# A change to a kernel

A Trainium2 kernel in Tile for eight cores. Each change is traced through the code before it is run; then its result is given, and at the end why.

## The inputs

From the reference program:

~~~python
D_MODEL = 1024
BATCH = 1
SEQ = 512
DEPTH = 1
PLE_DIM = 256
N_ATT_HEADS = 8
ATT_HEAD_DIM = 64
ATT_WIDTH = N_ATT_HEADS * ATT_HEAD_DIM
KV_RANK = 128
N_IDX_HEADS = 8
IDX_HEAD_DIM = 64
TOPK_MAX = 256
Q_BLOCK = 128
D_CONV = 512
CONV_GROUPS = 8
CONV_K = 3
D_FF = 2816
FFN_CONV_K = 3
N_BRANCHES = 2
LN_EPS = 1e-5
DEEPNORM_ALPHA = (2.0 * DEPTH) ** 0.25
DEEPNORM_BETA = (8.0 * DEPTH) ** -0.25
IN_SPLITS = (ATT_WIDTH, KV_RANK, N_IDX_HEADS * IDX_HEAD_DIM, IDX_HEAD_DIM, N_IDX_HEADS,
             D_CONV, D_CONV, D_CONV, D_MODEL, D_MODEL)
IN_WIDTH = sum(IN_SPLITS)
kernel_name = "hybrid_dsa_shortconv_convffn_deepnorm_ple"
~~~

The reference program's inputs, by name, type and shape, before any split over the cores:

~~~text
x: bfloat16 [1, 512, 1024]
p: bfloat16 [1, 1, 512, 256]
ln_emb_g: bfloat16 [1024]
ln_emb_b: bfloat16 [1024]
w_in: bfloat16 [1, 1024, 4808]
b_gate: bfloat16 [1, 2, 1024]
kv_norm_g: bfloat16 [1, 128]
w_uk: bfloat16 [1, 8, 128, 64]
w_uv: bfloat16 [1, 8, 128, 64]
k_idx_ln_g: bfloat16 [1, 64]
k_idx_ln_b: bfloat16 [1, 64]
mix_conv_w: bfloat16 [1, 3, 512]
mix_conv_b: bfloat16 [1, 512]
w_br_att: bfloat16 [1, 512, 1024]
w_br_conv: bfloat16 [1, 512, 1024]
w_o: bfloat16 [1, 1024, 1024]
ln1_g: bfloat16 [1, 1024]
ln1_b: bfloat16 [1, 1024]
w_ffn_up: bfloat16 [1, 1024, 5632]
ffn_conv_w: bfloat16 [1, 3, 5632]
ffn_conv_b: bfloat16 [1, 5632]
w_ffn_down: bfloat16 [1, 2816, 1024]
w_ple_gate: bfloat16 [1, 1024, 1024]
b_ple_gate: bfloat16 [1, 1024]
w_ple: bfloat16 [1, 256, 1024]
ln2_g: bfloat16 [1, 1024]
ln2_b: bfloat16 [1, 1024]
~~~

## The kernel

This version passes the check below. Parts that the changes do not touch are left out, as marked.

~~~python
import numpy as np
import ml_dtypes
from concourse import mybir
import concourse.bass as bass
from concourse.libnrt import PhysicalAddress
from concourse.replica_groups import get_dma_mask_from_physical, logical_to_physical_core_id
BF = mybir.dt.bfloat16
F32 = mybir.dt.float32
FH = mybir.dt.float16
ACTF = mybir.ActivationFunctionType
OP = mybir.AluOpType
AX = mybir.AxisListType
D = 1024
ALPHA = 2.0 ** 0.25
EPS = 1e-5
NEG = -1e30
RG = [list(range(8))]
def input_shard_spec():
    tok = ("core_a", "core_b", "hbm")
    return {
        "x": (None, tok, None),
        "p": (None, None, tok, None),
    }
def kernel(tc, ins, outs):
# ... lines 25 to 36 left out
    with tc.sbuf_pool(name="sb", bufs=1) as sb, tc.sbuf_pool(name="wk", bufs=2) as wk, \
            tc.psum_pool(name="ps", bufs=4) as psb, tc.psum_pool(name="pss", bufs=3) as pss, \
            tc.psum_pool(name="pst", bufs=1) as pst:
        def big(name):
            return psb.tile([128, 512], F32, name=name, tag="big")
        def small(name, shape=(128, 512), dt=F32):
            return pss.tile(list(shape), dt, name=name, tag="small")
        def tpt(name, shape, dt=BF):
            return pst.tile(list(shape), dt, name=name, tag="tp")
        def ld(o, i):
            return sp.dma_start(out=o, in_=i)
        H0 = sb.tile([128, 8, 512], FH, name="H0")
        KK = sb.tile([128, 8, 128], FH, name="KK")
        CC = sb.tile([128, 8, 64], FH, name="CC")
        GA = sb.tile([128, 8, 2, 64], BF, name="GA")
        CY = sb.tile([64, 8, 64], BF, name="CY")
        H1 = [sb.tile([128, 8, 256], BF, name=f"H1{j}") for j in range(2)]
        E = [sb.tile([128, 8, 256], BF, name=f"E{j}") for j in range(2)]
        OG = [sb.tile([64, 8, w], BF, name=f"OG{j}") for j, w in enumerate((256, 256, 512))]
        with tc.collective(replica_groups=RG,
                           shared_outs=[t[:] for t in (H0, KK, CC, GA, CY, H1[0], H1[1], E[0], E[1], *OG)], sems=12) as cc, \
                tc.manual_schedule():
            sems = list(cc.sems)
            def gather(dst, src):
                s = sems.pop(0)
                inc = cc.remote_dma_broadcast_einops(dst[:], src, remote_sem=s, repeat="R p f -> S p R f")
                cc.wait_inc(s, inc, acquire=[dst[:]])
            def a2a(dst, src):
                s = sems.pop(0)
                inc = cc.remote_dma_broadcast_einops(dst, src, remote_sem=s, rearrange="R P S F -> S P R F")
                cc.wait_inc(s, inc, acquire=[dst])
            idf = sb.tile([128, 256], F32, name="idf")
            dve.memset(idf[:], 0.0)
            ib = sb.tile([128, 128], BF, name="ib")
            for c, base in ((0, 0), (128, 64), (128, -64)):
                pool.affine_select(out=idf[:, c:c + 128], in_=idf[:, c:c + 128], pattern=[[-1, 128]],
                                   compare_op=OP.not_equal, fill=1.0, base=base, channel_multiplier=1)
            wz = sb.tile([128, 512], BF, name="wz")
            dve.memset(wz[:], 0.0)
            half = sb.tile([128, 2], F32, name="half")
            dve.memset(half[:, 0:1], -0.5)
            dve.memset(half[:, 1:2], 0.5)
            def power(o, i, n, e):
                pool.tensor_tensor(out=o, in0=i, in1=half[0:n, e:e + 1], op=OP.pow)
            r8 = lambda v: v.rearrange("(k p) -> k p", p=128)
            row = lambda v: v.rearrange("(o d) -> o d", o=1)
            x_sb = sb.tile([64, D], BF, name="x_sb")
            ld(x_sb[:], ins["x"][0])
            PRa = sb.tile([16, 128], BF, name="PRa")
            act.dma_start(out=PRa[0:8, :], in_=r8(ins["ln_emb_g"][:]))
            ld(PRa[8:16, :], r8(ins["ln_emb_b"][:]))
            gbr = sb.tile([2, D], BF, name="gbr", tag="T5")
            wkq = sb.tile([128, 8, 712], BF, name="wkq", tag="WA")
# ... lines 90 to 93 left out
            PRb = sb.tile([32, 128], BF, name="PRb")
# ... lines 95 to 101 left out
            mk_sb = sb.tile([128, 256], BF, name="mk_sb")
            ld(mk_sb[:], c_mk[bass.ds(pid, 1)].rearrange("o p s -> (o p) s"))
            warm = sb.tile([128, 1], F32, name="warm")
            dve.memset(warm[:], 0.0)
            act.activation(out=warm[:], in_=warm[:], func=ACTF.Tanh)
            def keep_warm(n, alloc):
                d = alloc("wm") if n else None
                for _ in range(n):
                    pe.matmul(d[:], wz[:, 0:128], wz[:], start=True, stop=True)
            tpw = lambda name: tpt(name, [128, 512], F32)
            keep_warm(4, big)
            onec = sb.tile([128, 2], BF, name="onec")
            dve.memset(onec[:, 0:1], 1.0 / 1024.0)
            dve.memset(onec[:, 1:2], -1.0 / 1024.0)
            oner = sb.tile([1, 64], BF, name="oner")
            dve.memset(oner[:], 1.0)
            onef = sb.tile([64, 128], F32, name="onef")
            dve.memset(onef[:], 1.0)
            DL = sb.tile([65, 2, 64], FH, name="DL")
            dve.memset(DL[64:65, 0, :], 0.0)
            dve.memset(DL[64:65, 1, :], 1.0)
            INF = 3.0e38
            srt = sb.tile([128, 129], F32, name="srt")
            mn = sb.tile([128, 130], F32, name="mn")
            dve.memset(mn[:, 129:130], NEG * 0.1)
            dve.memset(srt[:, 0:1], INF)
            PQ = sb.tile([64, 128], BF, name="PQ")
            dve.memset(PQ[:], 0.0)
            PF = sb.tile([32, 352], BF, name="PF")
            dve.memset(PF[:], 0.0)
            qh = sb.tile([128, 4, 128], BF, name="qh")
            ql = sb.tile([128, 4, 128], BF, name="ql")
            dve.memset(qh[:], 0.0)
            dve.memset(ql[:], 0.0)
            qaT = sb.tile([128, 4, 128], FH, name="qaT")
            dve.memset(qaT[:], 0.0)
            cu = wk.tile([64, 514], FH, name="cu", tag="gu")
            pool.memset(cu[:, 0:2], 0.0)
            idh = sb.tile([128, 128], FH, name="idh")
            I2 = sb.tile([128, 64], BF, name="I2")
            dup = sb.tile([128, 2, 128], BF, name="dup")
# ... lines 143 to 145 left out
            st = sb.tile([64, 2, 6], F32, name="st")
# ... lines 147 to 153 left out
            PV = sb.tile([128, 16], F32, name="PV")
            act.copy(PV[:], tp[:])
            GBc = sb.tile([128, 8, 2], BF, name="GBc")
            act.copy(GBc[:], PV[:].rearrange("p (a k) -> p k a", a=2))
            xg = sb.tile([128, 8, 64], F32, name="xg", tag="T1")
            xh = sb.tile([128, 8, 64], BF, name="xh", tag="LNb")
            xl = sb.tile([128, 8, 64], BF, name="xl", tag="LNs")
# ... lines 161 to 163 left out
            mv = sb.tile([64, 2], F32, name="mv")
            dve.bn_aggr(out=mv[:], in_=st[:].rearrange("p a b -> p (a b)"))
            S2 = sb.tile([64, 2], F32, name="S2")
            v2 = sb.tile([64, 1], F32, name="v2")
            rs0 = sb.tile([64, 1], F32, name="rs0")
# ... lines 169 to 175 left out
            GB = sb.tile([2, 72], F32, name="GB")
# ... lines 177 to 184 left out
            R2 = sb.tile([2, 64], F32, name="R2")
            R2b = sb.tile([2, 2, 64], BF, name="R2b")
# ... lines 187 to 193 left out
            PVb = sb.tile([128, 32], F32, name="PVb")
# ... lines 195 to 199 left out
            dgr = sb.tile([64, 64], F32, name="dgr")
            dve.tensor_scalar(out=dgr[:], in0=idf[0:64, 0:64], scalar1=rs0[:], scalar2=None, op0=OP.mult)
            mvv = sb.tile([64, 2], F32, name="mvv")
            st2 = sb.tile([64, 6], F32, name="st2")
# ... lines 204 to 206 left out
            rs2 = sb.tile([64, 1], F32, name="rs2")
# ... lines 208 to 212 left out
            rv = sb.tile([64, 1], F32, name="rv")
# ... lines 214 to 218 left out
            h0y = sb.tile([128, 8, 64], F32, name="h0y", tag="T2")
            h0f = sb.tile([128, 8, 64], F32, name="h0f", tag="HF")
            h0T = sb.tile([128, 8, 64], FH, name="h0T")
            yh = sb.tile([128, 8, 64], BF, name="yh")
            yl = sb.tile([128, 8, 64], BF, name="yl", tag="T3")
# ... lines 224 to 226 left out
            kn = sb.tile([64, 2, 64], F32, name="kn")
            dve.tensor_scalar(out=kn[:], in0=pk[:, 0:64].unsqueeze(1).to_broadcast([64, 2, 64]),
                              scalar1=mvv[:, 0:1], scalar2=rs2[:], op0=OP.subtract, op1=OP.mult)
            pqs = [small("pq", (128, 2, 64)) for _ in range(2)]
            def q_mm(q, t, ks):
                for k in ks:
                    pe.matmul(pqs[t // 2][:, t % 2, :], wkq[:, k, 128 + 128 * t:256 + 128 * t], (yh, yl)[q][:, k, :],
                              start=(q + t % 2 + k == 0), stop=(q == 1 and t % 2 == 1 and k == 7))
            def q_evac(j):
                s2 = slice(2 * j, 2 * j + 2)
                for h in range(2):
                    a, z = 64 * h, 64 * h + 64
                    act.copy(qh[a:z, s2, a:z], pqs[j][a:z])
                for h in range(2):
                    a, z = 64 * h, 64 * h + 64
                    dve.tensor_tensor(out=ql[a:z, s2, a:z], in0=pqs[j][a:z], in1=qh[a:z, s2, a:z], op=OP.subtract)
            def yl_part(j):
                dve.tensor_tensor(out=yl[:, K4[j]], in0=h0y[:, K4[j]], in1=yh[:, K4[j]], op=OP.subtract)
            for t in (0, 1):
                q_mm(0, t, range(4))
            tpk = big("tpk")
            pe.transpose(tpk[:, 0:64], kn[:].rearrange("p a b -> p (a b)"), idf[0:64, 0:64])
            for t in (2, 3):
                q_mm(0, t, range(4))
            yl_part(0)
            kc = sb.tile([128, 2, 64], FH, name="kc")
            kf = sb.tile([128, 64], F32, name="kf")
            dve.tensor_scalar(out=kf[:], in0=tpk[:, 0:64], scalar1=col(0), scalar2=col(1), op0=OP.mult, op1=OP.add)
            dve.tensor_copy(kc[:, 0, :], kf[:])
            klast = dve.tensor_tensor(out=kc[:, 1, :], in0=kf[:], in1=kc[:, 0, :], op=OP.subtract)
            gather(KK, kc[:].rearrange("p a t -> p (a t)"))
            kTs = (KK[:, :, 0:64], KK[:, :, 64:128])
            cTa = CC[:]
            yl_part(1)
            RSb = sb.tile([128, 64], F32, name="RSb")
            act.copy(RSb[:], prb[:, 0:64])
            rsw = sb.tile([128, 1], F32, name="rsw")
            act.activation(out=rsw[:], in_=prb[:, 64:65], func=ACTF.Copy, scale=float(8 ** -0.5 * 64 ** -0.5))
            for j in range(2):
                dve.tensor_tensor(out=h0f[:, K4[j]], in0=h0y[:, K4[j]], in1=RSb[:].unsqueeze(1).to_broadcast([128, 4, 64]), op=OP.mult)
                act.copy(h0T[:, K4[j]], h0f[:, K4[j]])
            gather(H0, h0T[:].rearrange("p k t -> p (k t)"))
            for t in range(4):
                q_mm(0, t, range(4, 8))
            pw = big("pw")
            for j in range(16):
                pe.matmul(pw[64:128, 0:8], xs[j // 8][:, j % 8, :], wkq[:, j % 8, 704:712], start=(j == 0), stop=False)
            pe.matmul(pw[64:128, 0:8], R2[:], GB[:, 64:72], start=False, stop=True)
            for t in range(4):
                q_mm(1, t, range(8))
                if t % 2:
                    q_evac(t // 2)
            dve.tensor_tensor(out=I2[:], in0=ib[:, 0:64], in1=ib[:, 64:128], op=OP.add)
            wsel = sb.tile([128, 4], F32, name="wsel")
            dve.tensor_scalar(out=wsel[0:64, :], in0=pk[:, 64:72].rearrange("p (a b) -> p a b", b=2)[:, :, 0],
                              scalar1=rsw[0:64], scalar2=None, op0=OP.mult)
            dve.tensor_scalar(out=wsel[64:128, :], in0=pw[64:128, 0:8].rearrange("p (a b) -> p a b", b=2)[:, :, 1],
                              scalar1=rsw[64:128], scalar2=None, op0=OP.mult)
            held = [klast]
            def ldh(o, i):
                d = sp.dma_start(out=o, in_=i)
                if held:
                    tc.add_manual_dep(d.ins, held.pop().ins.name,
                                      mybir.DependencyInfo(mybir.DependencyClass.Sync, mybir.DependencyReason.DATA),
                                      reason="exchange first")
            wgt = sb.tile([128, 2, 8, 128], BF, name="wgt")
            wcx = sb.tile([128, 8, 2, 64], BF, name="wcx")
            wcb = sb.tile([128, 8, 64], BF, name="wcb")
            wuk = sb.tile([128, 8, 64], BF, name="wuk")
            wuv = sb.tile([128, 8, 64], BF, name="wuv")
# ... lines 297 to 303 left out
            wqa = sb.tile([128, 8, 512], BF, name="wqa", tag="WB")
# ... lines 305 to 312 left out
            p_sb = sb.tile([64, 256], BF, name="p_sb")
            ld(p_sb[:], ins["p"][0, 0])
            wpl = sb.tile([128, 2, D], BF, name="wpl")
            ld(wpl[:], ins["w_ple"][0].rearrange("(k p) c -> p k c", p=128))
            wbc = sb.tile([64, 8, D], BF, name="wbc", tag="WC")
# ... lines 318 to 320 left out
            Df = sb.tile([128, 4, 64], F32, name="Df")
            Dh = sb.tile([128, 4, 64], BF, name="Dh")
            Dl = sb.tile([128, 4, 64], BF, name="Dl")
            pool.tensor_tensor(out=Df[:], in0=I2[:].unsqueeze(1).to_broadcast([128, 4, 64]),
                               in1=wsel[:].unsqueeze(2).to_broadcast([128, 4, 64]), op=OP.mult)
            pool.tensor_copy(Dh[:], Df[:])
            pool.tensor_tensor(out=Dl[:], in0=Df[:], in1=Dh[:], op=OP.subtract)
            pool.tensor_copy(idh[:], idf[:, 0:128])
            for h in range(2):
                for j in range(2):
                    pool.tensor_copy(dup[:, h, 64 * j:64 * j + 64], ib[:, 64 * h:64 * h + 64])
            rh = sb.tile([128, 4, 512], BF, name="rh", tag="T5")
            rw = sb.tile([128, 4, 512], BF, name="rw", tag="T6")
            psc = small("psc", (128, 256))
            def raw(t):
                pr = big("pr")
                pe.matmul(pr[:], qh[:, t, :], kTs[0], start=True, stop=False)
                pe.matmul(pr[:], qh[:, t, :], kTs[1], start=False, stop=False)
                pe.matmul(pr[:], ql[:, t, :], kTs[0], start=False, stop=True)
                act.activation(out=rh[:, t, :], in_=pr[:], func=ACTF.Relu)
                dve.scalar_tensor_tensor(out=rw[:, t, :], in0=pr[:], scalar=0.0, in1=rh[:, t, :], op0=OP.max, op1=OP.subtract)
            def hsum(t, lo):
                for h in range(2):
                    o = psc[64 * h:64 * h + 64, :]
                    c = slice(256 * h, 256 * h + 256)
                    if lo:
                        pe.matmul(o, Dh[:, t, :], rw[:, t, c], start=False, stop=(t == 3))
                    else:
                        pe.matmul(o, Dh[:, t, :], rh[:, t, c], start=False, stop=False)
                        pe.matmul(o, Dl[:, t, :], rh[:, t, c], start=False, stop=False)
            for h in range(2):
                pe.matmul(psc[64 * h:64 * h + 64, :], ib[:, 64 * h:64 * h + 64], mk_sb[:], start=True, stop=False)
            for t in range(4):
                raw(t)
            for t in range(4):
                hsum(t, 0)
                if t:
                    hsum(t - 1, 1)
            hsum(3, 1)
            pkc = tpt("pkc", [64, 128], F32)
            for k in range(8):
                pe.matmul(pkc[:], h0T[:, k, :], wkq[:, k, 0:128], start=(k == 0), stop=(k == 7))
            sqj = sb.tile([64, 128], BF, name="sqj")
            ms = sb.tile([64, 1], F32, name="ms")
            act.activation(out=sqj[:], in_=pkc[:], func=ACTF.Square, scale=128.0 ** -0.5, accum_out=ms[:])
            mse = sb.tile([64, 1], F32, name="mse")
            pool.tensor_scalar(out=mse[:], in0=ms[:], scalar1=EPS, scalar2=None, op0=OP.add)
            rc = sb.tile([64, 1], F32, name="rc")
            power(rc[:], mse[:], 64, 0)
            cn = sb.tile([64, 128], FH, name="cn")
            act.activation(out=cn[:], in_=pkc[:], func=ACTF.Copy, scale=rc[:])
            tpc = tpt("tpc", [128, 64], FH)
            pe.transpose(tpc[:], cn[:], idh[0:64, 0:64])
            cc_ = sb.tile([128, 64], FH, name="ccT")
            act.copy(cc_[:], tpc[:])
            gather(CC, cc_[:])
            sc = sb.tile([128, 256], F32, name="sc")
            cur = psc
            for r in range(16):
                dve.max(out=srt[:, 1 + 8 * r:9 + 8 * r], in_=cur[:])
                if r < 15:
                    nxt = wk.tile([128, 256], F32, name="nxt")
                    dve.match_replace(out=nxt[:], in_to_replace=srt[:, 1 + 8 * r:9 + 8 * r], in_values=cur[:], imm_value=-INF)
                    cur = nxt
                if r == 0:
                    act.copy(sc[:], psc[:])
            pcx, pcb = big("pcx"), big("pcb")
            for k in range(8):
                pe.matmul(pcx[:], wcx[:, k].rearrange("p a c -> p (a c)"), H0[:, :, 64 * k:64 * k + 64],
                          start=(k == 0), stop=(k == 7))
            cvc = wk.tile([64, 512], F32, name="cvc", tag="ua0")
            act.copy(cvc[:], pcx[0:64, :])
            cvx = wk.tile([64, 512], F32, name="cvx", tag="ua1")
            act.copy(cvx[:], pcx[64:128, :])
            pool.tensor_tensor(out=cu[:, 2:514], in0=cvc[:], in1=cvx[:], op=OP.mult)
            PW = sb.tile([128, 64], F32, name="PW")
            PC = sb.tile([128, 3, 32], F32, name="PC")
            tp = small("tpPQ", (128, 64), BF)
            pe.transpose(tp[:], PQ[:], ib[0:64, 0:64])
            act.copy(PW[:], tp[:])
            hb = sb.tile([128, 2], F32, name="hb")
            act.activation(out=hb[:], in_=PW[:, 40:42], func=ACTF.Copy, scale=0.5)
            dgc = sb.tile([64, 3, 64], FH, name="dgc")
            for j in range(3):
                act.activation(out=dgc[:, j, :], in_=idf[0:64, 0:64], func=ACTF.Copy, scale=PW[0:64, 42 + j:43 + j])
            for k in range(8):
                pe.matmul(pcb[0:64, :], wcb[:, k, :], H0[:, :, 64 * k:64 * k + 64], start=(k == 0), stop=(k == 7))
            cvb = wk.tile([64, 512], F32, name="cvb", tag="sg")
            act.copy(cvb[:], pcb[0:64, :])
            pqa = small("pqa", (128, 4, 64))
            for t in range(4):
                for k in range(8):
                    pe.matmul(pqa[:, t, :], wqa[:, k, 128 * t:128 * t + 128], h0T[:, k, :], start=(k == 0), stop=(k == 7))
            act.copy(qaT[0:64, :, 0:64], pqa[0:64])
            act.copy(qaT[64:128, :, 64:128], pqa[64:128])
            wukT = sb.tile([128, 4, 128], BF, name="wukT")
            tp = tpt("tpuk", [128, 4, 128])
# ... lines 418 to 420 left out
            gsc = sb.tile([128, 1], F32, name="gsc")
            act.activation(out=gsc[:], in_=col(2), func=ACTF.Copy, scale=0.125)
            gs = sb.tile([128, 8, 2, 64], BF, name="gs")
            def gate(j, ks=range(8), pg=None):
                pg = pg or small("pg")
                for k in ks:
                    pe.matmul(pg[:], wgt[:, j, k, :], H0[:, :, 64 * k:64 * k + 64], start=(k == 0), stop=(k == 7))
                return pg
            def gate_act(j, pg):
                gt = wk.tile([128, 512], BF, name="gt")
                act.activation(out=gt[:], in_=pg[:], func=ACTF.Tanh, scale=0.5, bias=hb[:, j:j + 1])
                pool.tensor_scalar(out=gs[:, :, j, :], in0=gt[:].rearrange("p (s t) -> p s t", s=8),
                                   scalar1=0.5, scalar2=0.5, op0=OP.mult, op1=OP.add)
# ... lines 434 to 436 left out
            ca = wk.tile([64, 512], F32, name="ca", tag="ua0")
            act.activation(out=ca[:], in_=pcv[0:64, :], func=ACTF.Identity, bias=PW[0:64, 45:46])
            cy = sb.tile([64, 512], BF, name="cy")
# ... lines 440 to 442 left out
            wba = sb.tile([128, 4, D], BF, name="wba", tag="WD")
# ... lines 444 to 446 left out
            wo = sb.tile([128, 8, D], BF, name="wo")
# ... lines 448 to 456 left out
            qlT = sb.tile([128, 512], FH, name="qlT")
            act.activation(out=qlT[:], in_=pql[:].rearrange("p h q -> p (h q)"), func=ACTF.Copy, scale=gsc[:])
            gate_act(0, pg0)
            cN = sb.tile([128, 4, 128], FH, name="cN")
# ... lines 461 to 471 left out
            GL = sb.tile([65, D], BF, name="GL")
            ld(GL[0:64, :], ins["ln1_g"][:].to_broadcast([64, D]))
            ld(GL[64:65, :], ins["ln1_b"][:])
            bpg = sb.tile([1, D], BF, name="bpg")
            ld(bpg[:], ins["b_ple_gate"][:])
            wup = sb.tile([128, 2, 8, 352], BF, name="wup", tag="WA")
# ... lines 478 to 482 left out
            wdn = sb.tile([128, 3, D], BF, name="wdn", tag="WB")
# ... lines 484 to 486 left out
            wpg = sb.tile([128, 8, D], BF, name="wpg", tag="WC")
# ... lines 488 to 493 left out
            pTs = sb.tile([128, 2, 64], BF, name="pTs")
# ... lines 495 to 509 left out
            thr = sb.tile([128, 1], F32, name="thr")
            dve.tensor_reduce(out=thr[:], in_=mn[:], axis=AX.X, op=OP.max)
            mb = sb.tile([128, 256], BF, name="mb")
            dve.tensor_scalar(out=mb[:], in0=sc[:], scalar1=thr[:], scalar2=NEG, op0=OP.is_lt, op1=OP.mult)
            PT = sb.tile([128, 4, 512], FH, name="PT", tag="T5")
            pos = {}
            olT = sb.tile([128, 8, 64], BF, name="olT")
            pats = {}
            atT = sb.tile([128, 4, 64], BF, name="atT")
            nms, exs, sms, dgs = [], [], [], []
            def att_max(t):
                for h in range(2):
                    pe.matmul(pls[t][:, 256 * h:256 * h + 256], dup[:, h, :], mb[:], start=False, stop=(h == 1))
                nm = sb.tile([128, 1], F32, name=f"nm{t}")
                dve.tensor_reduce(out=nm[:], in_=pls[t][:], axis=AX.X, op=OP.max, negate=True)
                ex = sb.tile([128, 512], FH, name=f"ex{t}")
                sm = sb.tile([128, 1], F32, name=f"sm{t}")
                act.activation(out=ex[:], in_=pls[t][:], func=ACTF.Exp, bias=nm[:], accum_out=sm[:])
                exs.append(ex)
                sms.append(sm)
            def att_recip(t, eng):
                ri = sb.tile([128, 1], F32, name=f"ri{t}")
                dve.reciprocal(out=ri[:], in_=sms[t][:])
                dg = sb.tile([128, 128], FH, name=f"dg{t}")
                eng.tensor_scalar(out=dg[:], in0=ib[:], scalar1=ri[:], scalar2=1.0, op0=OP.mult, op1=OP.mult)
                dgs.append(dg)
            def att_pp(t, eng):
                pp = big("pp")
                for c in range(4):
                    pe.matmul(pp[:, 128 * c:128 * c + 128], exs[t][:, 128 * c:128 * c + 128], dgs[t][:], start=True, stop=True)
                if eng is act:
                    act.copy(PT[:, t, :], pp[:])
                else:
                    dve.tensor_copy(PT[:, t, :], pp[:])
            def att_out(t):
                if t % 2 == 0:
                    pos[t // 2] = big("po")
                po = pos[t // 2]
                q = 128 * (t % 2)
                for c in range(4):
                    pe.matmul(po[:, q:q + 128], cN[:, c, :], PT[:, t, 128 * c:128 * c + 128],
                              start=(c == 0), stop=(c == 3))
            def att_val(j):
                o = olT[:, 4 * j:4 * j + 4, :].rearrange("p h q -> p (h q)")
                if j == 0:
                    act.activation(out=o, in_=pos[j][:, 0:256], func=ACTF.Copy, scale=col(2))
                else:
                    dve.tensor_scalar(out=o, in0=pos[j][:, 0:256], scalar1=col(2), scalar2=None, op0=OP.mult)
                pats[j] = small("pat", (128, 2, 64))
            def att_val_mm(j):
                for h in range(4 * j, 4 * j + 4):
                    q0 = 64 * (h % 2)
                    pe.matmul(pats[j][q0:q0 + 64, h // 2 - 2 * j, :], wuv[:, h, :], olT[:, h, :], start=True, stop=True)
            pbc = small("pbc", (128, 8, 64))
            def pbc_mm(ms):
                for m in ms:
                    for r in range(8):
                        pe.matmul(pbc[:, m, :], wbc[:, r, 128 * m:128 * m + 128], CY[:, r, :], start=(r == 0), stop=(r == 7))
            for t in range(4):
                att_max(t)
                if t == 2:
                    att_recip(0, pool)
            att_recip(1, pool)
            pbc_mm(range(5))
            att_pp(0, dve)
            att_recip(2, pool)
            att_recip(3, dve)
            att_pp(1, act)
            att_pp(2, dve)
            att_pp(3, act)
            pbc_mm(range(5, 8))
            att_out(0)
            att_out(1)
            att_val(0)
            att_out(2)
            att_out(3)
            att_val(1)
            att_val_mm(0)
            act.copy(atT[:, 0:2], pats[0][:])
            keep_warm(1, tpw)
            att_val_mm(1)
            dve.tensor_copy(atT[:, 2:4], pats[1][:])
            pbas = [tpt("pba", [128, 4, 64], F32), big("pba")[:, 0:256].rearrange("p (m t) -> p m t", m=4)]
            def pba_mm(j, ks):
                for m in range(4):
                    for k in ks:
                        pe.matmul(pbas[j][:, m, :], wba[:, k, 512 * j + 128 * m:512 * j + 128 * m + 128], atT[:, k, :],
                                  start=(m + k == 0), stop=(m == 3 and k == 3))
            for ks in (range(2), range(2, 4)):
                for j in range(2):
                    pba_mm(j, ks)
            gcs = sb.tile([128, 8, 64], F32, name="gcs", tag="T3")
            act.copy(gcs[:], pbc[:])
            gcv = sb.tile([128, 8, 64], F32, name="gcv", tag="T4")
            pool.tensor_tensor(out=gcv[:], in0=gcs[:], in1=GA[:, :, 1, :], op=OP.mult)
            mg1 = sb.tile([128, 8, 64], F32, name="mg1", tag="T1")
            mgT = sb.tile([128, 8, 64], BF, name="mgT")
            pwos = [small("pwo", (128, 4, 64)) for _ in range(2)]
            def pwo_mm(j, ks):
                for m in range(4):
                    for k in ks:
                        pe.matmul(pwos[j][:, m, :], wo[:, k, 512 * j + 128 * m:512 * j + 128 * m + 128], mgT[:, k, :],
                                  start=(m + k == 0), stop=(m == 3 and k == 7))
            for j in range(2):
                dve.tensor_tensor(out=mg1[:, K4[j]], in0=pbas[j][:], in1=GA[:, K4[j], 0, :], op=OP.mult)
                dve.tensor_tensor(out=mgT[:, K4[j]], in0=mg1[:, K4[j]], in1=gcv[:, K4[j]], op=OP.add)
                for q in range(2):
                    pwo_mm(q, range(4 * j, 4 * j + 4))
            class LN:
                def __init__(self, name, gl):
                    self.n, self.gl = name, gl
                    self.y = sb.tile([128, 8, 64], F32, name=name + "y", tag="T2")
                    self.yb = sb.tile([128, 8, 64], BF, name=name + "yb", tag="LNb")
                    self.ysq = sb.tile([128, 8, 64], BF, name=name + "sq", tag="LNs")
                    self.pm = tpt(name + "pm", [64, 3], F32)
                def stats(self, j):
                    s = K4[j]
                    dve.tensor_copy(self.yb[:, s], self.y[:, s])
                    act.activation(out=self.ysq[:, s], in_=self.y[:, s], func=ACTF.Square)
                def stats_mm(self, warm=3):
                    keep_warm(warm, big)
                    for j in range(2):
                        for q, t in ((0, self.yb), (1, self.ysq)):
                            for k in range(4 * j, 4 * j + 4):
                                pe.matmul(self.pm[:, 2 * q:2 + q], t[:, k, :], onec[:, 0:2 - q], start=(q + k == 0), stop=(q == 1 and k == 7))
                def rstd(self):
                    n, s = self.n, self.pm
                    v = sb.tile([64, 2], F32, name=n + "v")
                    dve.tensor_scalar(out=v[:, 0:1], in0=s[:, 0:1], scalar1=s[:, 1:2], scalar2=s[:, 2:3], op0=OP.mult, op1=OP.add)
                    dve.tensor_scalar(out=v[:, 1:2], in0=v[:, 0:1], scalar1=EPS, scalar2=EPS, op0=OP.add, op1=OP.max)
                    self.rm = sb.tile([64, 1], F32, name=n + "rm")
                    power(self.rm[:], v[:, 1:2], 64, 0)
                def coef(self, fill):
                    n = self.n
                    self.rstd()
                    dve.tensor_scalar(out=DL[0:64, 0, :], in0=ib[0:64, 0:64], scalar1=self.rm[:], scalar2=None, op0=OP.mult)
                    dve.tensor_scalar(out=DL[0:64, 1, :], in0=ib[0:64, 0:64], scalar1=self.rm[:], scalar2=self.pm[:, 1:2],
                                      op0=OP.mult, op1=OP.mult)
                    self.ab = []
                    fill()
                    for j in range(2):
                        ab = big(n + "ab")
                        for k in range(4):
                            c = 512 * j + 128 * k
                            pe.matmul(ab[:, 128 * k:128 * k + 128], self.gl[:, c:c + 128],
                                      DL[:].rearrange("p a t -> p (a t)"), start=True, stop=True)
                        self.ab.append(ab[:].rearrange("p (k a t) -> p k a t", k=4, a=2))
                    self.z = sb.tile([128, 8, 64], F32, name=n + "z", tag="T3")
                def mul(self, j):
                    dve.tensor_tensor(out=self.z[:, K4[j]], in0=self.y[:, K4[j]], in1=self.ab[j][:, :, 0, :], op=OP.mult)
                def add(self, j, o):
                    return dve.tensor_tensor(out=o[:, K4[j]], in0=self.z[:, K4[j]], in1=self.ab[j][:, :, 1, :], op=OP.add)
            plv = sb.tile([128, 8, 64], F32, name="plv")
            def ple_value():
                ppl = small("ppl", (128, 8, 64))
                for m in range(8):
                    for k in range(2):
                        pe.matmul(ppl[:, m, :], wpl[:, k, 128 * m:128 * m + 128], pTs[:, k, :], start=(k == 0), stop=(k == 1))
                act.activation(out=plv[:], in_=ppl[:], func=ACTF.Copy, scale=0.5)
                keep_warm(4, big)
                return plv
            l1 = LN("l1", GL)
            for j in range(2):
                dve.scalar_tensor_tensor(out=l1.y[:, K4[j]], in0=h0f[:, K4[j]], scalar=ALPHA, in1=pwos[j][:], op0=OP.mult, op1=OP.add)
                l1.stats(j)
            l1.stats_mm()
            l1.coef(ple_value)
            keep_warm(3, tpw)
            h1T = sb.tile([128, 8, 64], BF, name="h1T")
            h1f = sb.tile([128, 8, 64], F32, name="h1f")
            for j in range(2):
                l1.mul(j)
                held.append(l1.add(j, h1T))
                gather(H1[j], h1T[:, K4[j]].rearrange("p k t -> p (k t)"))
            for j in range(2):
                l1.add(j, h1f)
            for q in range(2):
                ldh(wpg[:, 4 * q:4 * q + 4, 512:1024], wpgv[:, 4 * q:4 * q + 4, 512:1024])
            gb2 = sb.tile([64, 2, D], BF, name="gb2", tag="T5")
            ld(gb2[:, 0], ins["ln2_g"][:].to_broadcast([64, D]))
            ld(gb2[:, 1], ins["ln2_b"][:].to_broadcast([64, D]))
            pgt = sb.tile([128, 8, 64], F32, name="pgt", tag="T4")
            res = sb.tile([128, 8, 64], F32, name="res", tag="HF")
            def ple_gate(j):
                ppg = small("ppg", (128, 4, 64))
                for m in range(4):
                    c = 512 * j + 128 * m
                    pe.matmul(ppg[:, m, :], bpg[:, c:c + 128], oner[:], start=True, stop=False)
                    for k in range(8):
                        pe.matmul(ppg[:, m, :], wpg[:, k, c:c + 128], h1T[:, k, :], start=False, stop=(k == 7))
                act.activation(out=pgt[:, K4[j]], in_=ppg[:], func=ACTF.Tanh, scale=0.5)
                dve.scalar_tensor_tensor(out=plv[:, K4[j]], in0=pgt[:, K4[j]], scalar=1.0, in1=plv[:, K4[j]], op0=OP.add, op1=OP.mult)
                dve.scalar_tensor_tensor(out=res[:, K4[j]], in0=h1f[:, K4[j]], scalar=ALPHA, in1=plv[:, K4[j]], op0=OP.mult, op1=OP.add)
            ple_gate(0)
            fT = sb.tile([128, 3, 512], BF, name="fT", tag="T6")
            W3 = (128, 128, 96)
            pus, uas = {}, {}
            def up_mm(i, h, ks):
                w = W3[i]
                if (i, h) not in pus:
                    pus[i, h] = big("pu")
                for k in ks:
                    pe.matmul(pus[i, h][0:w, :], wup[:, h, k, 128 * i:128 * i + w],
                              H1[k // 4][:, :, 64 * (k % 4):64 * (k % 4) + 64], start=(k == 0), stop=(k == 7))
            def up_evac(i, h):
                w, r, pu = W3[i], 4 * h, pus[i, h]
                ua = wk.tile([128, 512], F32, name=f"ua{h}")
                act.activation(out=ua[0:w, :], in_=pu[0:w, :], func=ACTF.Identity, scale=PC[0:w, i, r + 2:r + 3], bias=PC[0:w, i, r + 3:r + 4])
                uas[i, h] = ua
            def up_tap(i, h, d):
                w, r, pu, ua = W3[i], 4 * h + 2 - d, pus[i, h], uas[i, h]
                dve.scalar_tensor_tensor(out=ua[0:w, d:512], in0=pu[0:w, 0:512 - d], scalar=PC[0:w, i, r:r + 1],
                                         in1=ua[0:w, d:512], op0=OP.mult, op1=OP.add)
            def up_gate(i):
                w = W3[i]
                sg = wk.tile([128, 512], F32, name="sg")
                act.activation(out=sg[0:w, :], in_=uas[i, 0][0:w, :], func=ACTF.Tanh, scale=0.5)
                gu = wk.tile([128, 512], F32, name="gu")
                if i < 2:
                    pool.tensor_tensor(out=gu[0:w, :], in0=uas[i, 0][0:w, :], in1=sg[0:w, :], op=OP.mult)
                    pool.tensor_tensor(out=gu[0:w, :], in0=gu[0:w, :], in1=uas[i, 0][0:w, :], op=OP.add)
                else:
                    dve.scalar_tensor_tensor(out=gu[0:w, :], in0=sg[0:w, :], scalar=1.0, in1=uas[i, 0][0:w, :],
                                             op0=OP.add, op1=OP.mult)
                return gu
            def up_fin(i, gu):
                w = W3[i]
                dve.tensor_tensor(out=fT[0:w, i, :], in0=gu[0:w, :], in1=uas[i, 1][0:w, :], op=OP.mult)
            gus = []
            for i in range(3):
                for h in range(2):
                    up_mm(i, h, range(8))
                    up_evac(i, h)
                    up_tap(i, h, 1)
                    up_tap(i, h, 2)
                    if i and not h:
                        up_fin(i - 1, gus[i - 1])
                gus.append(up_gate(i))
            up_fin(2, gus[2])
            D2a = sb.tile([128, 2, 8, 4, 64], BF, name="D2a", tag="WD")
            pds = {}
            def down_mm(m, iis):
                if m not in pds:
                    pds[m] = (big, big, small, small, small, tpw, big, big)[m]("pd")
                for i in iis:
                    w = W3[i]
                    pe.matmul(pds[m][:], wdn[0:w, i, 128 * m:128 * m + 128], fT[0:w, i, :], start=(i == 0), stop=(i == 2))
            def down_ev(m):
                o = D2a[:, m // 4, :, m % 4, :]
                src = pds[m][:].rearrange("p (s t) -> p s t", s=8)
                if m == 7:
                    act.copy(o[:, 0:4], src[:, 0:4])
                    dve.tensor_copy(o[:, 4:8], src[:, 4:8])
                elif m % 2 == 0:
                    act.copy(o, src)
                else:
                    dve.tensor_copy(o, src)
            for m in range(7):
# ... lines 768 to 772 left out
                down_ev(m)
            a2a(E[0][:], D2a[:, 0].rearrange("p s m t -> p s (m t)"))
            for m in range(4, 8):
                down_mm(m, range(3) if m > 6 else (2,))
                down_ev(m)
            a2a(E[1][:], D2a[:, 1].rearrange("p s m t -> p s (m t)"))
            ple_gate(1)
            l2 = LN("l2", None)
            yT = [big("yT") for _ in range(2)]
            def to_rows(j):
                for k in range(4 * j, 4 * j + 4):
                    pe.transpose(yT[j][0:64, 128 * (k - 4 * j):128 * (k - 4 * j) + 128], l2.y[:, k, :], idf[:, 0:128])
            for j in range(2):
                pf = small("pf", (128, 4, 64))
                for r in range(8):
                    pe.matmul(pf[:].rearrange("p m t -> p (m t)"), ib[:], E[j][:, r, :], start=(r == 0), stop=(r == 7))
                dve.tensor_tensor(out=l2.y[:, K4[j]], in0=res[:, K4[j]], in1=pf[:], op=OP.add)
                l2.stats(j)
            to_rows(0)
            l2.stats_mm(0)
            to_rows(1)
            l2.rstd()
            orow = sb.tile([64, D], BF, name="orow", tag="T4")
            ov = out[0].rearrange("(r q) c -> q r c", q=64)
            QC = ((0, 256), (256, 512), (512, 1024))
            for j in range(2):
                c = slice(512 * j, 512 * j + 512)
                ot = sb.tile([64, 512], F32, name="ot", tag=("T1", "T3")[j])
                dve.scalar_tensor_tensor(out=ot[:], in0=yT[j][0:64, :], scalar=l2.pm[:, 1:2], in1=gb2[:, 0, c], op0=OP.add, op1=OP.mult)
                for a, z in (QC[0:2], QC[2:3])[j]:
                    dve.scalar_tensor_tensor(out=orow[:, a:z], in0=ot[:, a - 512 * j:z - 512 * j], scalar=l2.rm[:, 0:1], in1=gb2[:, 1, a:z], op0=OP.mult, op1=OP.add)
            so = [sems.pop(0) for _ in QC]
            for arm in tc.SwitchCoreId([mybir.EngineType.Pool, mybir.EngineType.SP], n=128):
# ... lines 806 to 812 left out
                if me == 0:
                    for j, (a, z) in enumerate(QC):
                        cc.wait_inc(so[j], sum(bin(m).count("1") for m in mask), acquire=[OG[j][:]])
                        sp.dma_start(out=ov[:, :, a:z], in_=OG[j][:])
~~~

## The check

Each version is built for the chip and then run in the instruction-level simulator with its race detector on. The run must end, and the outputs must be finite and agree with the reference within bounds. A version can fail by a data race, a semaphore race, a deadlock, NaN or inf, wrong values, a read of memory that it has not written, or a refusal by the build. The simulator fills memory that was never written with NaN and refuses most reads of bytes that still belong to an earlier tile. Tile gives a tile its slot at its first write; tiles of one tag take their slots in the order in which the code first writes them, while other ready work may be reordered; a deadlock over slots is found when the kernel is built.

## Change 1, to the kernel above

~~~diff
--- before.py
+++ after.py
@@ -50,11 +50,12 @@
         CC = sb.tile([128, 8, 64], FH, name="CC")
         GA = sb.tile([128, 8, 2, 64], BF, name="GA")
         CY = sb.tile([64, 8, 64], BF, name="CY")
-        H1 = [sb.tile([128, 8, 256], BF, name=f"H1{j}") for j in range(2)]
+        H1 = [sb.tile([128, 8, w], BF, name=f"H1{j}") for j, w in enumerate((128, 128, 256))]
+        H1k = lambda k: H1[min(k // 2, 2)][:, :, 64 * (k - 2 * min(k // 2, 2)):64 * (k - 2 * min(k // 2, 2)) + 64]
         E = [sb.tile([128, 8, 256], BF, name=f"E{j}") for j in range(2)]
         OG = [sb.tile([64, 8, w], BF, name=f"OG{j}") for j, w in enumerate((256, 256, 512))]
         with tc.collective(replica_groups=RG,
-                           shared_outs=[t[:] for t in (H0, KK, CC, GA, CY, H1[0], H1[1], E[0], E[1], *OG)], sems=12) as cc, \
+                           shared_outs=[t[:] for t in (H0, KK, CC, GA, CY, *H1, E[0], E[1], *OG)], sems=13) as cc, \
                 tc.manual_schedule():
             sems = list(cc.sems)
             def gather(dst, src):
@@ -268,14 +269,14 @@
             gather(H0, h0T[:].rearrange("p k t -> p (k t)"))
             for t in range(4):
                 q_mm(0, t, range(4, 8))
+            for t in range(4):
+                q_mm(1, t, range(8))
+                if t % 2:
+                    q_evac(t // 2)
             pw = big("pw")
             for j in range(16):
                 pe.matmul(pw[64:128, 0:8], xs[j // 8][:, j % 8, :], wkq[:, j % 8, 704:712], start=(j == 0), stop=False)
             pe.matmul(pw[64:128, 0:8], R2[:], GB[:, 64:72], start=False, stop=True)
-            for t in range(4):
-                q_mm(1, t, range(8))
-                if t % 2:
-                    q_evac(t // 2)
             dve.tensor_tensor(out=I2[:], in0=ib[:, 0:64], in1=ib[:, 64:128], op=OP.add)
             wsel = sb.tile([128, 4], F32, name="wsel")
             dve.tensor_scalar(out=wsel[0:64, :], in0=pk[:, 64:72].rearrange("p (a b) -> p a b", b=2)[:, :, 0],
@@ -348,10 +349,10 @@
                     else:
                         pe.matmul(o, Dh[:, t, :], rh[:, t, c], start=False, stop=False)
                         pe.matmul(o, Dl[:, t, :], rh[:, t, c], start=False, stop=False)
+            for t in range(4):
+                raw(t)
             for h in range(2):
                 pe.matmul(psc[64 * h:64 * h + 64, :], ib[:, 64 * h:64 * h + 64], mk_sb[:], start=True, stop=False)
-            for t in range(4):
-                raw(t)
             for t in range(4):
                 hsum(t, 0)
                 if t:
@@ -369,11 +370,6 @@
             power(rc[:], mse[:], 64, 0)
             cn = sb.tile([64, 128], FH, name="cn")
             act.activation(out=cn[:], in_=pkc[:], func=ACTF.Copy, scale=rc[:])
-            tpc = tpt("tpc", [128, 64], FH)
-            pe.transpose(tpc[:], cn[:], idh[0:64, 0:64])
-            cc_ = sb.tile([128, 64], FH, name="ccT")
-            act.copy(cc_[:], tpc[:])
-            gather(CC, cc_[:])
             sc = sb.tile([128, 256], F32, name="sc")
             cur = psc
             for r in range(16):
@@ -388,6 +384,11 @@
             for k in range(8):
                 pe.matmul(pcx[:], wcx[:, k].rearrange("p a c -> p (a c)"), H0[:, :, 64 * k:64 * k + 64],
                           start=(k == 0), stop=(k == 7))
+            tpc = tpt("tpc", [128, 64], FH)
+            pe.transpose(tpc[:], cn[:], idh[0:64, 0:64])
+            cc_ = sb.tile([128, 64], FH, name="ccT")
+            act.copy(cc_[:], tpc[:])
+            gather(CC, cc_[:])
             cvc = wk.tile([64, 512], F32, name="cvc", tag="ua0")
             act.copy(cvc[:], pcx[0:64, :])
             cvx = wk.tile([64, 512], F32, name="cvx", tag="ua1")
@@ -571,10 +572,12 @@
                     att_recip(0, pool)
             att_recip(1, pool)
             pbc_mm(range(5))
+            att_recip(2, pool)
             att_pp(0, dve)
-            att_recip(2, pool)
             att_recip(3, dve)
+            keep_warm(1, tpw)
             att_pp(1, act)
+            keep_warm(2, tpw)
             att_pp(2, dve)
             att_pp(3, act)
             pbc_mm(range(5, 8))
@@ -586,7 +589,6 @@
             att_val(1)
             att_val_mm(0)
             act.copy(atT[:, 0:2], pats[0][:])
-            keep_warm(1, tpw)
             att_val_mm(1)
             dve.tensor_copy(atT[:, 2:4], pats[1][:])
             pbas = [tpt("pba", [128, 4, 64], F32), big("pba")[:, 0:256].rearrange("p (m t) -> p m t", m=4)]
@@ -611,10 +613,18 @@
                         pe.matmul(pwos[j][:, m, :], wo[:, k, 512 * j + 128 * m:512 * j + 128 * m + 128], mgT[:, k, :],
                                   start=(m + k == 0), stop=(m == 3 and k == 7))
             for j in range(2):
-                dve.tensor_tensor(out=mg1[:, K4[j]], in0=pbas[j][:], in1=GA[:, K4[j], 0, :], op=OP.mult)
-                dve.tensor_tensor(out=mgT[:, K4[j]], in0=mg1[:, K4[j]], in1=gcv[:, K4[j]], op=OP.add)
+                K2 = [slice(4 * j + 2 * q, 4 * j + 2 * q + 2) for q in range(2)]
                 for q in range(2):
-                    pwo_mm(q, range(4 * j, 4 * j + 4))
+                    dve.tensor_tensor(out=mg1[:, K2[q]], in0=pbas[j][:, 2 * q:2 * q + 2, :], in1=GA[:, K2[q], 0, :], op=OP.mult)
+                for q in range(2):
+                    dve.tensor_tensor(out=mgT[:, K2[q]], in0=mg1[:, K2[q]], in1=gcv[:, K2[q]], op=OP.add)
+                if j == 0:
+                    for q in range(2):
+                        for h in range(2):
+                            pwo_mm(h, range(2 * q, 2 * q + 2))
+                else:
+                    for h in range(2):
+                        pwo_mm(h, range(4, 8))
             class LN:
                 def __init__(self, name, gl):
                     self.n, self.gl = name, gl
@@ -671,16 +681,25 @@
             l1 = LN("l1", GL)
             for j in range(2):
                 dve.scalar_tensor_tensor(out=l1.y[:, K4[j]], in0=h0f[:, K4[j]], scalar=ALPHA, in1=pwos[j][:], op0=OP.mult, op1=OP.add)
-                l1.stats(j)
+                act.activation(out=l1.ysq[:, K4[j]], in_=l1.y[:, K4[j]], func=ACTF.Square)
+            for j in range(2):
+                dve.tensor_copy(l1.yb[:, K4[j]], l1.y[:, K4[j]])
             l1.stats_mm()
             l1.coef(ple_value)
             keep_warm(3, tpw)
             h1T = sb.tile([128, 8, 64], BF, name="h1T")
             h1f = sb.tile([128, 8, 64], F32, name="h1f")
-            for j in range(2):
-                l1.mul(j)
-                held.append(l1.add(j, h1T))
-                gather(H1[j], h1T[:, K4[j]].rearrange("p k t -> p (k t)"))
+            def l1_mul(k, n):
+                dve.tensor_tensor(out=l1.z[:, k:k + n], in0=l1.y[:, k:k + n], in1=l1.ab[k // 4][:, k % 4:k % 4 + n, 0, :], op=OP.mult)
+            def l1_add(k, n):
+                held.append(dve.tensor_tensor(out=h1T[:, k:k + n], in0=l1.z[:, k:k + n], in1=l1.ab[k // 4][:, k % 4:k % 4 + n, 1, :], op=OP.add))
+                gather(H1[k // 2], h1T[:, k:k + n].rearrange("p k t -> p (k t)"))
+            l1_mul(0, 2)
+            l1_mul(2, 2)
+            l1_add(0, 2)
+            l1_add(2, 2)
+            l1_mul(4, 4)
+            l1_add(4, 4)
             for j in range(2):
                 l1.add(j, h1f)
             for q in range(2):
@@ -690,17 +709,18 @@
             ld(gb2[:, 1], ins["ln2_b"][:].to_broadcast([64, D]))
             pgt = sb.tile([128, 8, 64], F32, name="pgt", tag="T4")
             res = sb.tile([128, 8, 64], F32, name="res", tag="HF")
-            def ple_gate(j):
-                ppg = small("ppg", (128, 4, 64))
-                for m in range(4):
-                    c = 512 * j + 128 * m
+            def ple(m0, n):
+                ppg = small("ppg", (128, n, 64))
+                for m in range(n):
+                    c = 128 * (m0 + m)
                     pe.matmul(ppg[:, m, :], bpg[:, c:c + 128], oner[:], start=True, stop=False)
                     for k in range(8):
                         pe.matmul(ppg[:, m, :], wpg[:, k, c:c + 128], h1T[:, k, :], start=False, stop=(k == 7))
-                act.activation(out=pgt[:, K4[j]], in_=ppg[:], func=ACTF.Tanh, scale=0.5)
-                dve.scalar_tensor_tensor(out=plv[:, K4[j]], in0=pgt[:, K4[j]], scalar=1.0, in1=plv[:, K4[j]], op0=OP.add, op1=OP.mult)
-                dve.scalar_tensor_tensor(out=res[:, K4[j]], in0=h1f[:, K4[j]], scalar=ALPHA, in1=plv[:, K4[j]], op0=OP.mult, op1=OP.add)
-            ple_gate(0)
+                ms = slice(m0, m0 + n)
+                act.activation(out=pgt[:, ms], in_=ppg[:], func=ACTF.Tanh, scale=0.5)
+                dve.scalar_tensor_tensor(out=plv[:, ms], in0=pgt[:, ms], scalar=1.0, in1=plv[:, ms], op0=OP.add, op1=OP.mult)
+                dve.scalar_tensor_tensor(out=res[:, ms], in0=h1f[:, ms], scalar=ALPHA, in1=plv[:, ms], op0=OP.mult, op1=OP.add)
+            ple(0, 2)
             fT = sb.tile([128, 3, 512], BF, name="fT", tag="T6")
             W3 = (128, 128, 96)
             pus, uas = {}, {}
@@ -710,7 +730,7 @@
                     pus[i, h] = big("pu")
                 for k in ks:
                     pe.matmul(pus[i, h][0:w, :], wup[:, h, k, 128 * i:128 * i + w],
-                              H1[k // 4][:, :, 64 * (k % 4):64 * (k % 4) + 64], start=(k == 0), stop=(k == 7))
+                              H1k(k), start=(k == 0), stop=(k == 7))
             def up_evac(i, h):
                 w, r, pu = W3[i], 4 * h, pus[i, h]
                 ua = wk.tile([128, 512], F32, name=f"ua{h}")
@@ -737,8 +757,12 @@
                 dve.tensor_tensor(out=fT[0:w, i, :], in0=gu[0:w, :], in1=uas[i, 1][0:w, :], op=OP.mult)
             gus = []
             for i in range(3):
+                if i == 0:
+                    for ks in (range(2), range(2, 4)):
+                        for h in range(2):
+                            up_mm(i, h, ks)
                 for h in range(2):
-                    up_mm(i, h, range(8))
+                    up_mm(i, h, range(8) if i else range(4, 8))
                     up_evac(i, h)
                     up_tap(i, h, 1)
                     up_tap(i, h, 2)
@@ -776,7 +800,8 @@
                 down_mm(m, range(3) if m > 6 else (2,))
                 down_ev(m)
             a2a(E[1][:], D2a[:, 1].rearrange("p s m t -> p s (m t)"))
-            ple_gate(1)
+            ple(2, 2)
+            ple(4, 4)
             l2 = LN("l2", None)
             yT = [big("yT") for _ in range(2)]
             def to_rows(j):
~~~

### Trace

**Step 1. The diff, hunk by hunk.**
- H1: two [128,8,256] tiles become widths 128, 128, 256. `H1k` is new, `shared_outs` takes `*H1`, and sems goes from 12 to 13.
- `pw` (tag big) moves behind the second `q_mm`/`q_evac` pass.
- The `mk_sb` matmuls into `psc` move behind `raw(0..3)`.
- `tpc`, `cc_` and `gather(CC, ...)` move behind the top-k loop and the `pcx` matmuls.
- `att_recip(2, pool)` moves up. `keep_warm(1, tpw)` and `keep_warm(2, tpw)` are added, and one later `keep_warm(1, tpw)` is removed.
- mg1/mgT are computed in 2-chunk pieces, and the `pwo_mm` order changes.
- l1 statistics: the squares are issued before the bf16 copies.
- l1_mul/l1_add run in pieces (0,2), (2,2), (4,4), with three gathers.
- `ple_gate(j)` becomes `ple(m0,n)`: (0,2), then later (2,2) and (4,4).
- `up_mm` reads `H1k(k)`, and i=0 is interleaved over both h.

**Step 2. Does the semaphore list run out?** `gather` and `a2a` each pop one. KK, H0 and CC take 3, three H1 pieces take 3, E takes 2, and `so` takes 3: 11. GA and CY are shared outputs whose exchanges are in left-out lines; at one each the total is 13. The old count by the same rule was 3+2+2+3+2 = 12, equal to the old constant. The pop order is program order and identical on every core, so no two exchanges share a semaphore.

**Step 3. Does H1k address the right piece?** k=0: H1[0], 0:64. k=1: H1[0], 64:128. k=2: min(1,2)=1, offset 0. k=3: 64:128 of H1[1]. k=4: H1[2], offset 0. k=7: min(3,2)=2, 64·(7−4)=192, so 192:256. The sends use `H1[k // 2]` with k=0, 2, 4, giving 0, 1, 2. Sources have 2·64=128, 128 and 256 columns, matching the widths. Per-partition bytes stay 8·512·2 in total, so space does not grow.

**Step 4. The moved `pw`.** It is the next big tile after `tpk` both before and after the move, and the q passes take no big. Its operands xs, wkq, R2 and GB are written earlier. `pqs` keeps its one start at q=0, t even, k=0, in its own bank. The reader `wsel` is still later in the code. Nothing opens here.

**Step 5. The moved mask matmuls.** Does `hsum` still accumulate onto a started bank? `psc` gets start=True for h=0 (quadrants 0–1) and h=1 (quadrants 2–3) before `hsum(0, 0)`; the Trainium skill's PSUM page says a start clears one bank over only the quadrants written, so h=1 leaves h=0's bits. `raw` writes only big tiles, which are drained by ACT and DVE. `psc` remains the next small after `pqs`, whose readers in `q_evac` are already issued.

**Step 6. The moved CC exchange: deadlock or stale read?** The tp tag has one slot. `pkc` is last read by `cn`, which is issued before `tpc`; `tpuk` comes after, behind `act.copy(cc_[:], tpc[:])`. PE now runs `pcx` first, which waits on H0. The H0 send was issued long before and depends on no CC data on any core, so no cycle across cores forms. ACT runs `cn`, the `sc` copy (needing only `psc`), `cc_`, then `cvc`. None waits on a later PE instruction: tpc's transpose precedes `pcb`. Pool's `cu` product follows the exchange in code, as its inputs do. CC's users sit in left-out lines after `wukT`, later than the moved gather.

**Step 7. Attention order.** `dgs` is appended in order 0, 1, 2, 3, so `dgs[t]` still matches. `att_pp(0)` needs dgs[0], set earlier. The reciprocal for t=2 on DVE waits only on exp(2) on ACT, which depends on the already issued `att_max(2)` matmuls.
The new warm tiles use the tp slot. Can an older tp tile have a reader issued after this point? The printed code from here to the old warm call reads pp, po, pats and SBUF tiles, none from tp. The warm tiles have no reader and the following `pba` takes the slot after them on PE. The lines that fill earlier tp tiles are partly left out. The warm writes use `wz`, set at the start.

**Step 8. mg1, mgT and pwo.** j=0: K2 = 0:2, 2:4. j=1: 4:6, 6:8. `pbas[j][:, 2q:2q+2, :]`, `GA[:, K2[q], 0, :]` and the outputs are all [128,2,64], with only one PSUM input.
PE order is (h0,k0-1), (h1,k0-1), (h0,k2-3), (h1,k2-3), (h0,k4-7), (h1,k4-7). Does a start wipe a partial sum? The only start per bank is m+k==0, its first matmul; m=1..3 at k=0 find clear bits and overwrite. The last is m=3, k=7 with stop. Each mgT piece is written before its matmuls in the code, and the pieces are disjoint columns.

**Step 9. l1 statistics.** Both halves of `yb` and `ysq` are written before `stats_mm`. LNb and LNs are separate tags, each first written once here, so swapping the engines' order does not swap any slot sequence.

**Step 10. l1 pieces.** l1_mul(0,2), (2,2), (4,4) cover z 0..7. `ab[k // 4][:, k % 4:k % 4 + n, ...]` gives ab[0] 0:2, ab[0] 2:4, ab[1] 0:4. Each add reads the z range written before it. h1f then reads full z. DVE same-engine dependencies are covered by generated waits.
`held` gets three entries and the two printed `ldh` calls pop the (4,4) and (2,2) adds; (0,2) stays unpopped. Does any data need that third edge? It is only an ordering dependency, and the wpg columns loaded are 512:1024, so nothing is lost.

**Step 11. ple pieces.** Chunks 0-1, 2-3, 4-7 cover all eight once, so `plv` is updated once per chunk. (0,2) reads wpg columns 0:256, (2,2) reads 256:512, outside the delayed half. Each m starts after the preceding m's sum is complete, so the bit clear is harmless. Small slots: after pd2, pd3, pd4 come two ppg and two pf; each predecessor is released by `down_ev` or Tanh issued earlier. All `res` is written before the l2 additions. The local `ms` does not touch the outer tile.

**Step 12. The interleaved up projection.** i=0: h0 k0-1, h1 k0-1, h0 k2-3, h1 k2-3, h0 k4-7, h1 k4-7: each k once, start at 0, stop at 7, in separate banks. The big order is ab0, ab1, pu00, pu01, four slots. pu10 needs ab0's release, by the h1f adds issued earlier on DVE. `up_evac(0,0)` follows k=7. i=1 and 2 use range(8).

**Step 13. Weighing.** No fault was followed to a failure. The riskiest new access is the H1 read in three exchanged pieces, closed by `cc.wait_inc(s, inc, acquire=[dst[:]])` for each piece and by the arithmetic of `H1k`. Remaining doubt lies in the left-out uses of tp and in the collective's thirteenth semaphore. The forecast is a pass.

Verdict before the run: it passes the check (chance of passing: 86 in 100).

### Result

The version passed the check.

## Why change 1 passed

A near version deadlocked:

~~~text
concourse.bass_interp.DeadlockException: Deadlock detected!
Tile pd_1312 (needed by I-1313, InstMatmult from kernel.py::782) is waiting for a slot of tag 'small' of pool 'pss' (bufs=3); all of that tag's slots are held by pd_1308, pd_1310, ppg_1188.
If the tiles on a line above must be live at the same time, raise bufs= for their tag or give some of them another tag.
Core 0, ins I-1315, InstMatmult from kernel.py::782 deadlocked waiting for instruction I-1313, InstMatmult from kernel.py::782 to start in instruction I-1315
Core 0, ins I-1317, InstMatmult from kernel.py::782 deadlocked waiting for instruction I-1315, InstMatmult from kernel.py::782 to start in instruction I-1317
[cut]
~~~

From that version to this one:

~~~diff
--- before.py
+++ after.py
@@ -710,18 +710,16 @@
             pgt = sb.tile([128, 8, 64], F32, name="pgt", tag="T4")
             res = sb.tile([128, 8, 64], F32, name="res", tag="HF")
-            ppg = {}
-            def ple_mm(j, ms):
-                if j not in ppg:
-                    ppg[j] = small("ppg", (128, 4, 64))
-                for m in ms:
-                    c = 512 * j + 128 * m
-                    pe.matmul(ppg[j][:, m, :], bpg[:, c:c + 128], oner[:], start=True, stop=False)
+            def ple(m0, n):
+                ppg = small("ppg", (128, n, 64))
+                for m in range(n):
+                    c = 128 * (m0 + m)
+                    pe.matmul(ppg[:, m, :], bpg[:, c:c + 128], oner[:], start=True, stop=False)
                     for k in range(8):
-                        pe.matmul(ppg[j][:, m, :], wpg[:, k, c:c + 128], h1T[:, k, :], start=False, stop=(k == 7))
-            def ple_act(j):
-                act.activation(out=pgt[:, K4[j]], in_=ppg[j][:], func=ACTF.Tanh, scale=0.5)
-                dve.scalar_tensor_tensor(out=plv[:, K4[j]], in0=pgt[:, K4[j]], scalar=1.0, in1=plv[:, K4[j]], op0=OP.add, op1=OP.mult)
-                dve.scalar_tensor_tensor(out=res[:, K4[j]], in0=h1f[:, K4[j]], scalar=ALPHA, in1=plv[:, K4[j]], op0=OP.mult, op1=OP.add)
-            ple_mm(0, range(2))
+                        pe.matmul(ppg[:, m, :], wpg[:, k, c:c + 128], h1T[:, k, :], start=False, stop=(k == 7))
+                ms = slice(m0, m0 + n)
+                act.activation(out=pgt[:, ms], in_=ppg[:], func=ACTF.Tanh, scale=0.5)
+                dve.scalar_tensor_tensor(out=plv[:, ms], in0=pgt[:, ms], scalar=1.0, in1=plv[:, ms], op0=OP.add, op1=OP.mult)
+                dve.scalar_tensor_tensor(out=res[:, ms], in0=h1f[:, ms], scalar=ALPHA, in1=plv[:, ms], op0=OP.mult, op1=OP.add)
+            ple(0, 2)
             fT = sb.tile([128, 3, 512], BF, name="fT", tag="T6")
             W3 = (128, 128, 96)
@@ -803,8 +801,6 @@
                 down_ev(m)
             a2a(E[1][:], D2a[:, 1].rearrange("p s m t -> p s (m t)"))
-            ple_mm(0, range(2, 4))
-            ple_act(0)
-            ple_mm(1, range(4))
-            ple_act(1)
+            ple(2, 2)
+            ple(4, 4)
             l2 = LN("l2", None)
             yT = [big("yT") for _ in range(2)]
~~~

The place most likely to break is the `small` tag (`bufs=3`) during the down projection. There the tuple in `down_mm` gives m = 2, 3 and 4 a `small` tile each, while the early PLE tile `ppg` came from the same tag before them.

The near version issued `ple_mm(0, range(2))` early. The rest of that tile's matmuls, `ple_mm(0, range(2, 4))`, and its reader `ple_act(0)` came only after both `a2a` sends. Its message names the holders `pd_1308`, `pd_1310`, `ppg_1188`, with `pd_1312` waiting. The ids suggest that `pd_1308` and `pd_1310` had each received only their first matmul, so both were still open when the third, `pd_1312`, was to get its first (likely: the filling lines are left out). The third needed the slot of `ppg_1188`, whose release stood behind it in PE order.

The passing version keeps each tile's matmuls and reader together. `ple(0, 2)` fills its two chunks and issues `act.activation(out=pgt[:, ms], in_=ppg[:], func=ACTF.Tanh, scale=0.5)` before any down matmul, so the slot frees without needing a later PE instruction. Chunks 2 and 3 take a fresh tile in `ple(2, 2)`. The kernel before the change was protected alike: `ple_gate(0)` filled and read its tile whole.

The rule, that under `tc.manual_schedule()` some slot of the tag must be releasable without work queued behind its waiter, comes from the message and the code.

On a chip. No chip run of this version is shown, and a pass in the simulator leaves that open.

The trace in hindsight. Step 11 comes nearest to the deciding place. It follows the `small` slots "after pd2, pd3, pd4", and for those it is right: three back, the two later `ppg` tiles follow pd2 and pd3, and the two `pf` follow pd4 and `ple(2, 2)`. It does not ask what pd4 itself needs, which is the slot of `ple(0, 2)`, freed by the early Tanh. Step 13 names the H1 pieces as riskiest instead. Steps 2, 4, 6, 7 and 10 rest partly on left-out lines: the GA and CY exchanges, the writes of `xs`, the users of CC, the earlier tp tiles, and any further `ldh`. The pass settles the doubts about tp and the thirteenth semaphore for the build and the simulator.

To carry over. When a PSUM tile's fill is split around other work, count the tiles of its tag that are open together in between, and check that its reader does not depend on matmuls queued behind the one waiting for its slot.
